# A change to a kernel

A Trainium2 kernel in Tile. Each change is traced through the code before it is run; then its result is given, and at the end why.

## The inputs

From the reference program:

~~~python
D_MODEL = 1024
BATCH = 1
SEQ = 256
DEPTH = 2
CTX_LEN = 256
GRID_W = 64
N_MIXERS = 2
N_HEADS = 16
N_KV_HEADS = 4
HEAD_DIM = D_MODEL // N_HEADS
KV_GROUP = N_HEADS // N_KV_HEADS
ROPE_PAIRS_PER_AXIS = HEAD_DIM // 4
ROPE_THETA = 10000.0
Q_BLOCK = 128
CONV_WIDTH = 31
CONV_PAD = CONV_WIDTH // 2
D_FF = (((8 * D_MODEL + 2) // 3 + 255) // 256) * 256
N_CONV_LAYERS = (DEPTH + N_MIXERS - 1) // N_MIXERS
N_ATTN_LAYERS = DEPTH // N_MIXERS
N_MOD = 6
EPS = 1e-6
HEAD_DIM_2 = 64
ROPE_DIMS = HEAD_DIM_2 // 4
ROPE_THETA_2 = 500000.0
CONV_W = 3
CONV_WIDTH_2 = 512
DIFF_HEADS = 4
DIFF_V_DIM = 2 * HEAD_DIM_2
NSA_HEADS = 8
NSA_GROUPS = 2
NSA_HPG = NSA_HEADS // NSA_GROUPS
CMP_BLOCK = 32
CMP_STRIDE = 16
SEL_BLOCK = 64
SEL_TOPK = 16
N_LOCAL_SEL = 2
WINDOW = 512
PHI_HIDDEN = 128
BRANCH_WIDTH = 512
N_BRANCHES = 3
D_FF_2 = 2816
ALPHA = (2 * DEPTH) ** 0.25
BETA = (8 * DEPTH) ** -0.25
LN_EPS = 1e-5
NEG = -1e30
BIG = 1e30
D_IN = sum(COL_SIZES)
def setup_inputs(seed=0):
    out = dict(first_inputs(seed))
    for name, value in second_inputs(seed + 1).items():
        if name != "x":
            out[name + "_2"] = value
    return out
def setup_inputs(seed=0):
    import zlib
    import numpy as np
    out = dict(_drawn_inputs(seed))
    spreads = {}
    factors = {'conv_b_pw1': 8.0,
     'conv_b_dw': 7.356,
     'conv_ln_b': 8.0,
     'conv_b_pw2': 6.771,
     'attn_q_g': 8.0,
     'attn_k_g': 8.0,
     'diff_subln_2': 8.0,
     'nsa_cmp_pos_2': 7.119,
     'ffn_conv_b_2': 6.073}
    for name, (base, spread) in spreads.items():
        noise = np.random.default_rng([zlib.crc32(name.encode()), seed]).standard_normal(out[name].shape)
        drawn = base * np.exp(spread * noise) if base else spread * noise
        out[name] = __import__('jax').numpy.asarray(drawn.astype(out[name].dtype))
    for name, factor in factors.items():
        out[name] = (out[name] * factor).astype(out[name].dtype)
    return out
~~~

## The kernel

This version passes the check below. Parts that the changes do not touch are left out, as marked.

~~~python
import math
from contextlib import ExitStack
from heapq import heappop, heappush
import numpy as np
import concourse.bass as bass
import concourse.tile as tile
from concourse import mybir
F32 = mybir.dt.float32
F32R = mybir.dt.float32r
BF16 = mybir.dt.bfloat16
I32 = mybir.dt.int32
AF = mybir.ActivationFunctionType
ALU = mybir.AluOpType
AX = mybir.AxisListType
PSUM = bass.MemoryType.PSUM
D = 1024
T = 256
# ... lines 18 to 51 left out
def plan():
# ... lines 53 to 111 left out
    for l in range(2):
# ... lines 113 to 123 left out
        vv = np.concatenate([kv(3, 0), kv(3, 1), kv(5, 0), kv(5, 1)])
# ... lines 125 to 297 left out
    def rearrange(self, pattern, **sizes):
        return self._to(lambda x: x.rearrange(pattern, **sizes), _rearrange(self.idx, pattern, sizes))
# ... lines 300 to 322 left out
        self.whole = tag.space == "psum"
# ... lines 324 to 332 left out
        self.tiles, self.next = [], 0
# ... lines 334 to 337 left out
        self.before, self.over = [], [[] for _ in range(bufs)]
# ... lines 339 to 348 left out
class Pool:
# ... lines 350 to 358 left out
    def tile(self, shape, dtype, tag=None, bufs=1, name=None):
        tag = tag or name
        if self.kind == "psum":
            width, space = 512, "psum"
        else:
            width = math.prod(shape[1:]) // (2 if dtype == BF16 else 1)
            space = "plain"
            if self.kind == "early":
                space = "early"
            elif dtype == F32R:
                space = "round" if self.kind == "all" else "late"
        g = self.tags.get(tag)
        if g is None:
            g = self.tags[tag] = Tag(self, space, width, bufs)
        assert g.space == space
        g.width = max(g.width, width)
        t = Tile(g, shape, dtype)
        g.tiles.append(t)
        return t.view()
# ... lines 378 to 384 left out
class Recorder:
# ... lines 386 to 397 left out
    def record(self, lane, name, a, k):
# ... lines 399 to 401 left out
        if name == "dma_start":
            o.eng = "SP"
            if self.queue:
                if self.queue is not True:
# ... lines 406 to 410 left out
        for x, w in o.acc:
            t, m = x.t, x.mask()
            keep = []
            for p, pm, pw in t.seen:
                if (w or pw) and pm & m and p is not o:
                    o.preds[p.i] = p
                if not (w and not (pm & ~m)) or p is o:
# ... lines 418 to 420 left out
            if not t.ops or t.ops[-1] is not o:
# ... lines 422 to 425 left out
    def cost(self, eng, name, a, k, o):
        out = a[0]
        n = math.prod(out.shape[1:]) if isinstance(out, View) else 0
        src = [x for x, w in o.acc if not w]
        ptr = sum(1 for x in src if math.prod(x.shape[1:]) == 1 and n > 1)
# ... lines 431 to 440 left out
                return c * (out.shape[0] / 128 + 0.02) if "tile_position" in k else c
            return max(107, n * 0.4167 + 3)
        if eng == "ACT":
            m = math.prod(src[0].shape[1:])
            o.act = ACT_SETS.get(a[2]) if name == "activation" else None
            nb = sum(1 for x in src[1:])
            return (50 if src[0].t.whole else 93) + 0.8333 * m + 93 * nb + (93 if "accum_out" in k else 0)
        if eng == "POOL":
# ... lines 449 to 452 left out
            if len(src) == 1:
# ... lines 454 to 456 left out
            return 69 + 6.25 * n
        if name in ("reduce_max", "reduce_sum"):
# ... lines 459 to 465 stand in the diff
        done = []
        for p in self.pools:
# ... lines 468 to 496 left out
    def place(self, space, off, width):
        if space == "psum":
            return self.banks[off // 512][:, :]
        return self.areas[space][:, off:off + width]
    def schedule(self):
# ... lines 502 to 507 left out
        for o in reversed(ops):
# ... lines 509 to 511 left out
            if o.eng == "PE":
                if nxt is not None:
# ... lines 514 to 518 left out
        for n in range(ROUNDS):
            t = self.forward()
            if best is None or t < best[0]:
# ... lines 522 to 530 left out
    def shift(self):
# ... lines 532 to 548 left out
        while left:
            best = None
            for e in ENGINES:
# ... lines 552 to 557 left out
                if best is None or t < best[0]:
# ... lines 559 to 712 left out
    def emit(self, tc, fill):
        real = lambda x: x.place() if isinstance(x, View) else x
        with ExitStack() as es:
# ... lines 716 to 718 left out
            self.banks = [b.tile([128, 512], F32, name=f"bank{i}") for i in range(self.height["psum"] // 512)]
# ... lines 720 to 723 left out
            for o in sorted(self.order, key=lambda o: (o.start, o.i)):
                while fills and fills[-1][0] <= o.start:
                    _, b, n = fills.pop()
                    for _ in range(n):
                        self.nc.tensor.matmul(self.banks[b][:, :128], *map(real, fill), start=True, stop=True)
                if early and any(x.t.tag.space == "late" for x, _ in o.acc):
# ... lines 730 to 742 left out
class Stream:
# ... lines 744 to 746 left out
    def next(self, label, t=None):
# ... lines 748 to 755 left out
        return Chunk([self.split(t[:, c:min(c + HALF, cols)]) for c in range(0, cols, HALF)])
    def split(self, src):
        n = src.shape[1]
        hi, lo = (self.pool.tile([128, HALF], F32R, tag=g, bufs=self.nsp) for g in ("hi", "lo"))
        self.nc.scalar.copy(hi[:, :n], src)
        self.nc.vector.tensor_sub(lo[:, :n], src, hi[:, :n].bitcast(F32))
        return hi, lo
class Kern:
    def __init__(self, nc, tc, I, out, dbg=None, stop=None):
        self.nc, self.tc, self.I, self.out = Recorder(nc), tc, I, out
# ... lines 766 to 778 left out
    def bank(self, tag, name=None):
# ... lines 780 to 792 left out
    def mm3(self, out, wh, wl, xh, xl, start, stop):
        mm = self.nc.tensor.matmul
        mm(out, wh, xh, start=start, stop=False)
        mm(out, wh, xl, start=False, stop=False)
        mm(out, wl, xh, start=False, stop=stop)
    def mm_late(self, terms):
        mm = self.nc.tensor.matmul
# ... lines 800 to 802 left out
        for o, wh, _, _, xl, _, last in terms:
            mm(o, wh, xl, start=False, stop=last)
    def split(self, hi, lo, src, scale=None):
        if scale is None:
            self.nc.scalar.copy(hi, src)
            self.nc.vector.tensor_sub(lo, src, hi.bitcast(F32))
# ... lines 809 to 814 stand in the diff
        return (lambda k: self.ah[:, v, k, :]), (lambda k: self.al[:, v, k, :])
    def kouter(self, label, nch, acts, banks):
        ah, al = acts
        nm = 2 * len(banks)
        last = 2 * nch - 1
        for c in range(nch):
            w = self.ws.next(label(c))
            term = lambda kk, m: (banks[m // 2][:, (m % 2) * T:(m % 2) * T + T], *w.hl((kk * nm + m) * 128, 128),
                                  ah(2 * c + kk), al(2 * c + kk), c + kk + m % 2 == 0, 2 * c + kk == last and m % 2 == 1)
            if c == nch - 1:
                for m in range(nm):
                    for kk in range(2):
                        self.mm3(*term(kk, m))
            else:
                self.mm_late([term(kk, m) for kk in range(2) for m in range(nm)])
    def pair(self, label, acts, n=T, tag="mm"):
        ah, al = acts
# ... lines 832 to 837 left out
        self.mm_late([(outs[m], *w.hl((k * 2 + m) * 128, 128), ah(k), al(k), k == 0 and (n == 512 or m == 0),
                       k == KT - 1 and (n == 512 or m == 1)) for k in range(KT) for m in range(2)])
        return outs if n == 512 else b
    def pairs_skewed(self, labels):
# ... lines 842 to 845 left out
        for v in range(2):
            ah, al = self.act(v)
            for w, o in zip(ws, outs):
                self.mm_late([(o[m][:, v * T:v * T + T], *w.hl((k * 2 + m) * 128, 128), ah(k), al(k), k == 0 and v == 0,
                               k == KT - 1 and v == 1) for k in range(KT) for m in range(2)])
        return outs
    def rsqrt(self, src, scale, eps, y=None):
        nc = self.nc
        n = src.shape[-1]
        if y is None:
            y = self.sc.tile([128, 8], F32, tag="rs", bufs=4, name="rs")[:, :n]
        nc.vector.tensor_scalar(y, src, scale, eps, op0=ALU.mult, op1=ALU.add)
# ... lines 858 to 864 left out
    def feature_means(self, tiles, tag):
        nc, banks = self.nc, []
        for k, xs in enumerate(tiles):
            n = xs[0].shape[-1]
            per = 512 // n
            for q, x in enumerate(xs):
                if q // per == len(banks):
                    banks.append(self.bank(tag, "part"))
                c, j = q % per * n, 32 * (k % 4)
                nc.tensor.matmul(banks[q // per][j:j + 32, c:c + n], self.cst("ones"), x, start=(k < 4 and c == 0),
                                 stop=(k >= 4 and (q % per == per - 1 or q == len(xs) - 1)), tile_position=(0, j))
        nq, nt = len(xs), n // 128
        parts = []
        for i, b in enumerate(banks):
            w = min(nq - i * per, per) * n
            s = (self.s512 if w > T else self.s256)("part")
            nc.scalar.copy(s[:, :w], b[:, :w])
            parts += [s[:, c:c + 128] for c in range(0, w, 128)]
        b = self.bank(tag, "means")
        for i, s in enumerate(parts):
            nc.tensor.matmul(b[:, i:i + 1], s, self.cst("mean"), start=(i == 0), stop=(i == nq * nt - 1))
# ... lines 886 to 897 left out
    def mod_steps(self, l, g, tag):
# ... lines 899 to 908 left out
        nc.scalar.copy(s, b)
# ... lines 910 to 913 left out
        for v in range(2):
            src = t.rearrange("p (i j r) -> p j i r", i=4, j=4)[:, :, :, v]
            nc.vector.tensor_add(self.mod[l][:, v, g * 16:(g + 1) * 16].rearrange("p (j i) -> p j i", j=4), src, bm)
# ... lines 917 to 935 left out
    def modulate(self, v, AB, tag, r=None):
        nc = self.nc
        if r is None:
# ... lines 939 to 941 left out
    def modulate_tile(self, v, k, AB, r):
        nc, (A, B) = self.nc, AB
        t, hi, b = self.s256("mt"), self.ah[:, v, k], B[:, v, k:k + 1]
        nc.vector.scalar_tensor_tensor(t, self.xs[:, v, k], A[:, v, k:k + 1], r, op0=ALU.mult, op1=ALU.mult)
        nc.scalar.activation(hi, t, AF.Identity, bias=b)
        nc.vector.scalar_tensor_tensor(self.al[:, v, k], t, b, hi.bitcast(F32), op0=ALU.add, op1=ALU.subtract)
# ... lines 948 to 959 left out
    def first_products(self, up, places):
# ... lines 961 to 1003 left out
        banks = [self.bank("acc", "pw1") for _ in range(4)] + [self.bank("mm", "pw1") for _ in range(2)]
# ... lines 1005 to 1026 left out
    def layer0(self):
        nc, tc, xs = self.nc, self.tc, self.xs
        with ExitStack() as es:
# ... lines 1030 to 1033 left out
            with nc.tile_pool("l0c", "early") as up:
# ... lines 1035 to 1106 left out
                for v in range(2):
                    banks = [self.bank("acc") for _ in range(4)]
# ... lines 1109 to 1116 left out
            with nc.tile_pool("l0h") as hp:
# ... lines 1118 to 1138 left out
                for n, (lo_, hi_) in enumerate(L0_PARTS):
                    while done < min(hi_ + 1, FT):
# ... lines 1141 to 1156 left out
                        place(lo_ + NS)
                    nk = hi_ - lo_
                    last = hi_ == FT
                    for v in range(2 if last else 1):
                        for c in range(2):
                            w_ = self.ws.next(("down0", n, v, c))
                            if not last:
                                for m in range(4):
                                    b = self.bank("acc")
                                    for k in range(nk):
                                        sl = (lo_ + k) % NS
                                        self.mm3(b, *w_.hl((k * 4 + m) * 128, 128), hh[:, sl, :], hl[:, sl, :],
                                                 k == 0, k == nk - 1)
                                    o = y[:, 4 * c + m].rearrange("p a b -> p (a b)")
                                    if n == 0:
                                        nc.scalar.copy(o, b)
                                    else:
                                        nc.vector.tensor_add(o, o, b)
                            else:
                                for i in range(2):
                                    b = self.bank("acc")
                                    for m in range(2):
                                        for k in range(nk):
                                            sl = (lo_ + k) % NS
                                            self.mm3(b[:, m * T:m * T + T], *w_.hl((k * 4 + 2 * i + m) * 128, 128),
# ... lines 1182 to 1198 left out
    def column_sums_(self, sums):
        nc = self.nc
        th, tl = sums
        two = lambda name: self.s512(name).rearrange("p (a b) -> p a b", a=2)
        for c in range(2):
            parts = lambda v, k: [x[:, v, 4 * k + 2 * c:4 * k + 2 * c + 2, :] for x in (self.ah, self.al)]
# ... lines 1205 to 1219 left out
            self.split(*out(0), t1)
            t2 = less1(b22, t1, "t2")
            self.split(*out(1), t2)
            self.split(*out(2), less(b22, b12, "t3"))
            self.split(*parts(1, 0), less1(b21, t2, "t4"))
    def winograd(self, label, pool, sums):
# ... lines 1226 to 1231 left out
        wa = self.ws.split(w[:, :HALF])
        nc.vector.tensor_add(s1, a21, a22)
        nc.vector.tensor_sub(s2, s1, a11)
        ws = self.ws.split(p)
        nc.vector.tensor_sub(s3, a11, a21)
        nc.vector.tensor_sub(s4, a12, s2)
        wt = self.ws.split(q)
        wb = self.ws.split(w[:, 3 * 512:])
        b = lambda v, k: [x[:, v, 4 * k:4 * k + 4, :] for x in (self.ah, self.al)]
        t = lambda i: [x[:, i] for x in sums]
        def product(bank, ws, i, xs, first=False, last=False):
            for k in range(4):
                c = 512 * i + 128 * k
                self.mm3(bank[:, :T], ws[0][:, c:c + 128], ws[1][:, c:c + 128], xs[0][:, k], xs[1][:, k],
                         first and k == 0, last and k == 3)
        w, za, zb = (self.s512(n) for n in ("w", "za", "zb"))
        x, y = slice(0, T), slice(T, 2 * T)
        two = lambda z: z.rearrange("p (a b) -> p a b", a=2)
        def products(*terms):
            bank = self.bank("mm")
            for i, (wt, c, xs) in enumerate(terms):
                for k in range(4):
                    o = 512 * c + 128 * k
                    self.mm3(bank[:, i * T:i * T + T], wt[0][:, o:o + 128], wt[1][:, o:o + 128], xs[0][:, k], xs[1][:, k],
# ... lines 1256 to 1258 left out
        nc.scalar.copy(w, o)
# ... lines 1260 to 1281 left out
    def layer1(self):
        nc, tc, xs = self.nc, self.tc, self.xs
        with ExitStack() as es:
# ... lines 1285 to 1292 stand in the diff
                b, s = self.bank("tp", "hss"), self.s512("sq")
                nc.scalar.activation(s, src, AF.Square)
                for t in range(4):
# ... lines 1296 to 1298 left out
            def normed(src, g, name):
                y = head_rms(src)
                b, ye = self.bank("tp", "hr"), self.s512("ye")
                nc.scalar.copy(ye.rearrange("p (a b) -> p a b", a=8), y[:, :, None].to_broadcast([128, 8, 64]))
# ... lines 1303 to 1306 left out
                nc.scalar.mul(q, src, g)
                nc.vector.tensor_mul(q, q, b)
                return q
            def rope(q, n2):
                t = self.s512("rp")[:, :n2 * T]
                q3, t3 = (x.rearrange("p (a b) -> p a b", a=n2) for x in (q[:, :n2 * T], t))
                nc.vector.stream_shuffle(t, q[:, :n2 * T], PAIR_AX)
                bc = lambda c: self.cst(c)[:, None, :].to_broadcast([128, n2, T])
                nc.vector.tensor_mul(t3, t3, bc("s_ax"))
                nc.gpsimd.tensor_mul(q3, q3, bc("c_ax"))
                nc.gpsimd.tensor_add(q3, q3, t3)
            qs = [self.pair(("wq", c), self.act(), tag="acc") for c in range(4)]
            ks = self.pair(("wk",), self.act(0, 512), 512)
            rq = p.tile([128, 4, 8], F32, name="rq")
            def q_part(i):
                head_rms(qs[i], rq[:, i])
                q = self.s512("qn")
# ... lines 1324 to 1334 stand in the diff
            for i in range(1, 4):
                q_part(i)
            w = self.ws.next(("wv",))
            vb = [self.bank("mm", "v") for _ in range(2)]
            for t in range(4):
                o = vb[t // 2][:, (t % 2) * T:(t % 2) * T + T]
                for k in range(KT):
# ... lines 1342 to 1359 stand in the diff
                r_ = rq[:, i // 2, c:c + 1]
                nc.vector.reduce_max(sm[:, 0:1], b, axis=AX.X, negate=True)
                nc.vector.tensor_mul(sm[:, 0:1], sm[:, 0:1], r_)
                nc.scalar.activation(E, b.rearrange("p (a b) -> p a b", a=2), AF.Exp, bias=sm[:, 0:1], scale=r_,
                                     accum_out=sm[:, 1:2])
                nc.vector.reciprocal(sm[:, 1:2], sm[:, 1:2])
                nc.vector.tensor_scalar_mul(E, E, sm[:, 1:2])
                return E
            def trans(E):
                b = self.bank("tp", "tp")
# ... lines 1370 to 1376 stand in the diff
                for k in range(4):
                    for h in range(2):
                        c = i // 4 * 128 + 64 * h
                        nc.tensor.matmul(b[64 * h:64 * h + 64, :T], vv[:, k, c:c + 64], P[:, h, k // 2, k % 2],
                                         start=(k == 0), stop=(k == 3), tile_position=(0, 64 * h))
                self.split(oh[:, i, :], ol[:, i, :], b[:, :T])
            def wo(c):
                w = self.ws.next(("wo", c))
                for kk, m in [(kk, m) for m in range(8) for kk in range(2)]:
                    k, b = 2 * c + kk, kk * 8 + m
                    self.mm3(ob[m // 2][:, (m % 2) * T:(m % 2) * T + T], *w.hl(b * 128, 128), oh[:, k, :], ol[:, k, :],
                             k == 0 and m % 2 == 0, k == 7 and m % 2 == 1)
            steps = [(i, h, qt) for i in range(8) for h in range(2) for qt in range(2)]
            pend = []
            def finish():
                E, i, h, qt = pend.pop(0)
                trans(E)
                if (h, qt) == (1, 1):
# ... lines 1395 to 1406 left out
            self.split(hx[:, 1, :, T:], lx[:, 1, :, T:], B[:, 0, :, None].to_broadcast([128, 8, 2]))
            for k in range(KT):
                x, h, a = xs[:, 0, k], self.ah[:, 1, k], A[:, 0, k:k + 1]
                nc.scalar.activation(h, x, AF.Copy, scale=a)
                nc.vector.scalar_tensor_tensor(self.al[:, 1, k], x, a, h.bitcast(F32), op0=ALU.mult, op1=ALU.subtract)
# ... lines 1412 to 1414 left out
            nc.scalar.copy(r_, r)
        with ExitStack() as es:
# ... lines 1417 to 1420 left out
            banks = [self.bank("acc", "d1") for _ in range(4)]
# ... lines 1422 to 1435 left out
            self.updown(up_, ("down", 1), banks)
            self.resid(self.halves(banks), 0, self.mod_g(1, 1), "tp", True)
            for k in range(KT):
                self.split(self.ah[:, 0, k], self.al[:, 0, k], xs[:, 0, k])
        self.dump("x3", xs[:, 0])
    def hsplit(self, p, h):
        hh = p.tile([128, T], F32R, tag="hh", bufs=8, name="hh")
        hl = p.tile([128, T], F32R, tag="hl", bufs=8, name="hl")
        self.split(hh, hl, h)
        return hh, hl
    def updown(self, up_, label, banks):
        hs = {}
        def down(c):
            w = self.ws.next(label + (c,))
            last = c == FT // 2 - 1
            if last:
                order = [(kk, m) for m in range(8) for kk in range(2)]
            else:
                order = [(kk, m) for kk in range(2) for m in range(8)]
            for kk, m in order:
                k, b = 2 * c + kk, kk * 8 + m
                self.mm3(banks[m // 2][:, (m % 2) * T:(m % 2) * T + T], *w.hl(b * 128, 128), hs[k][0], hs[k][1],
# ... lines 1458 to 1463 left out
    def ln_resid(self, banks, g, b, tag, tag2, last=False, fold=False):
        nc, xs = self.nc, self.xs
        (hx, lx), h1, l1 = self.ax, self.ah[:, 1], self.al[:, 1]
        if fold:
            for i, c in enumerate((g, b)):
                self.split(hx[:, 1, :, T + i], lx[:, 1, :, T + i], c(0, KT))
        def sums():
            for k, y in enumerate(self.halves(banks)):
# ... lines 1472 to 1474 left out
                if fold:
                    nc.scalar.activation(h1[:, k], x, AF.Copy, scale=g(k))
# ... lines 1477 to 1479 left out
        if fold:
            m = xs[:, 1, 0]
            nc.scalar.copy(m, mean)
            mean = m
        for k in range(KT):
# ... lines 1485 to 1488 left out
            if last:
                o = self.s256("fin")
                nc.scalar.activation(o, t, AF.Identity, bias=b(k), scale=g(k))
                nc.sync.dma_start(self.out[:, k, :], o)
            else:
                nc.scalar.activation(self.ah[:, 0, k], t, AF.Identity, bias=b(k), scale=g(k))
                nc.vector.tensor_scalar(x, t, g(k), b(k), op0=ALU.mult, op1=ALU.add)
                nc.vector.tensor_sub(self.al[:, 0, k], x, self.ah[:, 0, k].bitcast(F32))
# ... lines 1497 to 1509 left out
    def folded_norm(self, label, tag, mean, r):
        nc, res, s = self.nc, [], self.s512("ft")
        for m, (o, c) in enumerate(self.folded(label, tag)):
# ... lines 1513 to 1515 left out
            nc.scalar.activation(t, t, AF.Identity, bias=c[:, 1:2], scale=-1.0)
        return s
    def mixing(self, l):
        nc, tc, xs, cp = self.nc, self.tc, self.xs, self.cp
        ah, al = self.ah, self.al
        mm = nc.tensor.matmul
        act = self.act()
        two = lambda x: x.rearrange("p (a b) -> p a b", a=2)
        with ExitStack() as es:
# ... lines 1525 to 1541 stand in the diff
                nc.vector.stream_shuffle(t, src, PAIR_PT)
                bc = lambda c: self.cst(c)[:, None, :].to_broadcast([128, 2, T])
# ... lines 1544 to 1559 stand in the diff
                for kk in range(4):
                    for t in range(2):
                        k = 4 * c + kk
# ... lines 1563 to 1576 stand in the diff
            ct = cf[:, :1632].rearrange("p (a b c) -> p a b c", a=2, b=3)
            mg = xs[:, 1]
            tg = [mg, None, None]
            yah, yal = (p.tile([128, 4, T], F32R, name=n) for n in ("yah", "yal"))
            ybh, ybl = ah[:, 1, 0:4], al[:, 1, 0:4]
            ych, ycl = ah[:, 1, 4:8], al[:, 1, 4:8]
# ... lines 1583 to 1592 stand in the diff
                    nc.gpsimd.tensor_copy(ct[:, i, 2, 0:32], self.v("pos", (l * 2 + i) * 32, 32))
                b = self.pair(("kcvc", l), act)
                q, t = self.s256("kc"), self.s256("kcr")
                nc.scalar.copy(q, b[:, :T])
# ... lines 1597 to 1600 left out
                for i, x in enumerate((q, b[:, T:])):
                    for g in range(2):
                        s = x[64 * g:64 * g + 64]
                        nc.scalar.copy(ct[0:64, i, g, 0:T], s)
                        nc.vector.tensor_copy(ct[64:128, i, g, 0:T - 1], s[:, 1:])
            def f_ng():
# ... lines 1607 to 1609 left out
                self.split(wr[:, 0], wr[:, 1], wg[:, :192])
                b = self.bank("mm", "ng")
                for k in range(KT):
                    self.mm3(b[:24, :T], wr[:, 0, k * 24:k * 24 + 24], wr[:, 1, k * 24:k * 24 + 24], act[0](k), act[1](k),
                             k == 0, k == KT - 1)
                gf = self.s256("gf")
                nc.scalar.activation(gf[:24], b[:24, :T], AF.Tanh, scale=0.5)
                b = self.bank("tp", "ngt")
                for qt in range(2):
                    nc.tensor.transpose(b[:, qt * 24:qt * 24 + 24], gf[:24, qt * 128:qt * 128 + 128],
                                        self.cst("ident")[:24, :24])
                nc.vector.tensor_scalar(gts.rearrange("p a b -> p (a b)"), b[:, :48], 0.5, 0.5, op0=ALU.mult, op1=ALU.add)
            def f_phi():
# ... lines 1623 to 1636 left out
                nc.scalar.copy(s[:, :128], b[:, :128])
# ... lines 1638 to 1640 left out
                nc.vector.tensor_copy(pb, b3[:, :, 34])
                for i in range(2):
                    nc.scalar.activation(hid[:, i, :], b3[:, i, :32], AF.Gelu, bias=pb[:, i:i + 1])
# ... lines 1644 to 1652 stand in the diff
                nc.vector.tensor_copy(vc[:15], b[:15, :128])
            def f_acv(j):
                if j == 0:
# ... lines 1656 to 1658 left out
                nc.scalar.copy(s, b[:, :T])
# ... lines 1660 to 1665 left out
            def f_ab(j):
# ... lines 1667 to 1669 left out
                self.split(yah[:, 2 * j:2 * j + 2, :], yal[:, 2 * j:2 * j + 2, :], two(s))
                if j == 1:
                    self.dump(f"ya{l}", yah)
            def f_mg(i, j):
                if tg[i] is None:
                    tg[i] = big([128, 8, T], F32, f"b{i}", f"tg{i}")
                b = self.pair(("mg", l, i, j), act)
                nc.scalar.activation(tg[i][:, 2 * j:2 * j + 2, :], two(b), AF.Tanh, scale=0.5)
            def f_br(i, c, yh, yl):
                w = self.ws.next(("br", l, i, c))
                for mp in range(2):
                    b = self.bank("mm", "br")
                    for k in range(4):
                        for m in range(2):
                            self.mm3(b[:, m * T:m * T + T], *w.hl((mp * 8 + k * 2 + m) * 128, 128), yh[:, k, :], yl[:, k, :],
                                     k == 0 and m == 0, k == 3 and m == 1)
                    s = slice(4 * c + 2 * mp, 4 * c + 2 * mp + 2)
                    t, o = tg[i][:, s, :], mg[:, s, :]
                    nc.vector.scalar_tensor_tensor(t, t, 1.0, two(b), op0=ALU.add, op1=ALU.mult)
                    if i > 0:
                        nc.gpsimd.tensor_add(o, o, t)
# ... lines 1691 to 1705 stand in the diff
                        nc.vector.tensor_tensor_reduce(e, S[:, qt * T:qt * T + n], self.cst("mask")[:, T - n:], -1.0, 3e38,
                                                       ALU.add, ALU.min, sm[:, 0, c:c + 1])
                        nc.scalar.activation(e, e, AF.Exp, bias=sm[:, 0, c:c + 1], scale=-1.0,
                                             accum_out=sm[:, 1, c:c + 1])
                    Es.append(E)
                nc.vector.reciprocal(sm[:, 1, :], sm[:, 1, :])
                return Es, sm[:, 1, :]
            def trans(E):
# ... lines 1714 to 1722 stand in the diff
                    nc.vector.tensor_scalar_mul(e0, e0, r[:, qt:qt + 1])
                    nc.vector.scalar_tensor_tensor(e0, e1, r[:, 2 + qt:3 + qt], e0, op0=ALU.mult, op1=ALU.add)
                return Es[0]
            dd = xs[:, 1, 0:4]
            def diff_b(h, E):
                trans(E)
                b = self.bank("tp", "do")
                for k in range(2):
                    mm(b[:, 128 * k:T], dv[:, k, h * 128:h * 128 + 128], E[:, 256 * k:256 + 128 * k], start=(k == 0), stop=(k == 1))
                nc.scalar.copy(dd[:, h, :], b[:, :T])
            def diff_norm():
# ... lines 1734 to 1741 left out
                for i in range(2):
                    c, s = self.bank("tp", "dr"), self.s512("yb")
                    self.spread(c, y[:, 4 * i:4 * i + 4])
                    nc.vector.scalar_tensor_tensor(two(s), dd[:, 2 * i:2 * i + 2, :], self.subl[:, l:l + 1], two(c),
# ... lines 1746 to 1752 stand in the diff
                    for qt in range(2):
                        e = part(Es[h], qt)
                        nc.vector.tensor_scalar_mul(e, e, r[:, 2 * h + qt:2 * h + qt + 1])
                return Es
            def cmp_a():
                E = q_.tile([128, 2, 2, 4, 16], F32, name="Ec")
                st = q_.tile([128, 2, 2, 4], F32, name="stc")
# ... lines 1760 to 1769 stand in the diff
                    nc.vector.tensor_add(e, S5[:, :, :, h, :], bc("cmask"))
                    nc.vector.reduce_max(st[:, h], e, axis=AX.X)
                    nc.vector.tensor_sub(e, e, st[:, h][:, :, :, None].to_broadcast([128, 2, 4, 16]))
# ... lines 1773 to 1779 left out
                return E
            state = {}
            def nsa_b(i, w, Es):
# ... lines 1783 to 1785 left out
                for h in range(2):
                    trans(Es[h])
                for k in range(2):
                    for h in range(2):
                        r = slice(64 * h, 64 * h + 64)
                        mm(b[r, 128 * k:], vs[:, k, w, r], Es[h][:, 256 * k:256 + 128 * k], start=(w == 0 and k == 0), stop=False,
                           tile_position=(0, 64 * h))
                if w == 1:
                    c = self.bank("tp", "ct")
                    for h in range(2):
                        for qt in range(2):
# ... lines 1797 to 1803 stand in the diff
                if w == 1:
                    self.split(ych[:, i, :], ycl[:, i, :], b)
            fill = [lambda: f_nq(0), lambda: f_nq(1), f_kskw, f_kcvc, f_ng]
# ... lines 1807 to 1811 left out
            work = [(lambda h=h: diff_a(h), lambda E, h=h: diff_b(h, E), 1) for h in range(4)]
            for i in range(4):
                for w in range(2):
                    work.append((lambda i=i, w=w: nsa_a(i, w), lambda E, i=i, w=w: nsa_b(i, w, E), 2))
            nf, tot = len(fill), sum(x[2] for x in work)
            prev, fi, cum = None, 0, 0
            for n, (a, b, wt) in enumerate(work):
# ... lines 1819 to 1829 left out
                E = a()
# ... lines 1831 to 1833 left out
                if prev is not None:
                    prev[0](prev[1])
                prev = (b, E)
# ... lines 1837 to 1843 left out
            banks = [self.bank("acc", "w_o") for _ in range(4)]
            self.kouter(lambda c: ("w_o", l, c), 4, act, banks)
            self.stats = self.ln_resid(banks, lambda k, n=1: self.v("ln1_g", l * 8 + k, n), lambda k, n=1: self.v("ln1_b", l * 8 + k, n),
                                       "tp", "acc", fold=True)
        self.dump(f"xm{l}", xs[:, 0])
    def conv_ffn(self, l):
        nc, tc = self.nc, self.tc
        with ExitStack() as es:
# ... lines 1852 to 1855 left out
            banks = [self.bank("acc", "d2") for _ in range(4)]
            def up_(j):
                b = first[j] if j < FOLD else self.pair(("up2", l, j), self.act())
                o = self.s512("cf")
                for m in range(2):
# ... lines 1861 to 1863 left out
                    nc.scalar.activation(c, ps, AF.Identity, bias=self.v("fcb", l * 44 + f), scale=w(2))
# ... lines 1865 to 1876 left out
            self.updown(up_, ("down2", l), banks)
            self.stats = self.ln_resid(banks, lambda k, n=1: self.v("ln2_g", l * 8 + k, n),
# ... lines 1879 to 1885 left out
    def trace(self):
        nc, I = self.nc, self.I
        with ExitStack() as es:
# ... lines 1889 to 1899 left out
            self.ax = [cp.tile([128, 2, 8, T + 2], F32R, name=n) for n in ("ah", "al")]
            self.ah, self.al = (x[:, :, :, :T] for x in self.ax)
# ... lines 1902 to 1906 left out
            nc.scalar.activation(self.csil[:, :, 0:2], self.v("cc", 0, 16).rearrange("p (a b) -> p a b", a=8), AF.Silu)
# ... lines 1908 to 1913 left out
    def lam(self):
# ... lines 1915 to 1918 left out
        src = self.I["lamv"]
        nc.sync.dma_start(lv, bass.AP(tensor=src.tensor, offset=src.offset, ap=[[0, 128], [1, 512]]))
# ... lines 1921 to 1931 left out
def kernel(**inputs):
# ... lines 1933 to 1936 left out
    I = {n: nc.dram_tensor(n, a.shape, mybir.dt.from_np(a.dtype), kind="ExternalInput").ap() for n, a in arrays.items()}
# ... lines 1938 to 1943 left out
~~~

## The check

Each version is built for the chip and then run in the instruction-level simulator with its race detector on. The run must end, and the outputs must be finite and agree with the reference within bounds. A version can fail by a data race, a semaphore race, a deadlock, NaN or inf, wrong values, a read of memory that it has not written, or a refusal by the build. The simulator fills memory that was never written with NaN and refuses most reads of bytes that still belong to an earlier tile. Tile gives a tile its slot at its first write; tiles of one tag take their slots in the order in which the code first writes them, while other ready work may be reordered; a deadlock over slots is found when the kernel is built.

## Change 1, to the kernel above

~~~diff
--- before.py
+++ after.py
@@ -459,7 +459,7 @@
             return 65 + 1.0417 * math.prod(src[0].shape[1:])
         if len(src) - ptr >= 2:
             return 68 + 1.0417 * n + 61 * ptr
-        return 67 + 0.52 * n + 62 * ptr
+        return 67 + (1.0417 if any(x.t.whole for x in src) else 0.52) * n + 62 * ptr
     def lay(self):
         self.height = dict.fromkeys(SPACES, 0)
         end = self.tick()
@@ -809,6 +809,19 @@
         else:
             self.nc.scalar.mul(hi, src, scale)
             self.nc.vector.scalar_tensor_tensor(lo, src, scale, hi.bitcast(F32), op0=ALU.mult, op1=ALU.subtract)
+    def split_queries(self, q, src, scale=None):
+        for h in range(2):
+            r, o = slice(64 * h, 64 * h + 64), slice(64 - 64 * h, 128 - 64 * h)
+            self.split(q[r, h], q[o, h], src[r], scale)
+    def split_keys(self, k, kl, src, half=None):
+        for h in range(2) if half is None else [half]:
+            r, o = slice(64 * h, 64 * h + 64), slice(64 - 64 * h, 128 - 64 * h)
+            self.split(k[r, h], kl[r], src[r])
+            self.nc.scalar.copy(k[o, h], src[r])
+    def mm_heads(self, out, h, q, k, kl, start, stop):
+        r = slice(64 * h, 64 * h + 64)
+        self.nc.tensor.matmul(out, q, k, start=start, stop=False)
+        self.nc.tensor.matmul(out, q[r], kl[r], start=False, stop=stop)
     def act(self, v=0, n=T):
         if n == 2 * T:
             return (lambda k: self.ah[:, :, k, :]), (lambda k: self.al[:, :, k, :])
@@ -1285,8 +1298,9 @@
             self.ps = es.enter_context(self.psum(acc=4, mm=2, tp=2))
             self.ring(es, "l1")
             p = es.enter_context(nc.tile_pool("l1"))
-            qh, ql = (p.tile([128, 8, T], F32R, name=n) for n in ("qh", "ql"))
-            kh, kl = (p.tile([128, 2, 512], F32R, name=n) for n in ("kh", "kl"))
+            qq = p.tile([128, 8, 2, T], F32R, name="qq")
+            kk = p.tile([128, 2, 2, 512], F32R, name="kk")
+            kl = p.tile([128, 2, 512], F32R, name="kl")
             vv = p.tile([128, 4, T], F32, name="vv")
             Et = p.tile([128, 2, 8, T], F32, name="Et")
             def head_rms(src, y=None):
@@ -1324,11 +1338,11 @@
                 nc.scalar.mul(q, qs[i], self.v("q_g"))
                 rope(q, 2)
                 q3 = q.rearrange("p (a b) -> p a b", a=2)
-                self.split(qh[:, 2 * i:2 * i + 2, :], ql[:, 2 * i:2 * i + 2, :], q3, 0.125)
+                self.split_queries(qq[:, 2 * i:2 * i + 2].rearrange("p i h t -> p h i t"), q3, 0.125)
             def k_part(m):
                 q = normed(ks[m], self.v("k_g"), "kn")
                 rope(q, 1)
-                self.split(kh[:, m, :], kl[:, m, :], q)
+                self.split_keys(kk[:, m], kl[:, m], q)
             q_part(0)
             k_part(0)
             k_part(1)
@@ -1342,18 +1356,16 @@
                     self.mm3(o, self.ah[:, t // 2, k, t % 2 * 128:t % 2 * 128 + 128], self.al[:, t // 2, k, t % 2 * 128:t % 2 * 128 + 128],
                              *w.hl(k * T, T), k == 0, k == KT - 1)
             for t in range(2):
-                nc.vector.tensor_copy(vv[:, 2 * t:2 * t + 2, :], vb[t].rearrange("p (a b) -> p a b", a=2))
+                nc.scalar.copy(vv[:, 2 * t:2 * t + 2, :], vb[t].rearrange("p (a b) -> p a b", a=2))
             for _ in range(L1_RAW):
                 next(self.mods)
             G, AB = self.mod_g(1, 0), self.mod_ab(1, 1)
             ob = [self.bank("acc", "o1") for _ in range(4)]
-            oh, ol = qh, ql
+            oh, ol = qq[:, :, 0], qq[:, :, 1]
             def scores(i, h, qt):
                 kvp = i // 4
                 b = self.bank("mm", "sc")
-                r = slice(64 * h, 64 * h + 64)
-                qs = slice(qt * 128, qt * 128 + 128)
-                self.mm3(b, qh[r, i, qs], ql[r, i, qs], kh[r, kvp, :], kl[r, kvp, :], True, True)
+                self.mm_heads(b, h, qq[:, i, h, qt * 128:qt * 128 + 128], kk[:, kvp, h], kl[:, kvp], True, True)
                 E = Et[:, i % 2, 4 * h + 2 * qt:4 * h + 2 * qt + 2]
                 sm = p.tile([128, 2], F32, tag="sm", bufs=6, name="sm")
                 c = 4 * (i % 2) + 2 * qt + h
@@ -1370,7 +1382,7 @@
                 for k in range(4):
                     nc.tensor.transpose(b[:, k * 128:k * 128 + 128], E[:, k // 2, k % 2 * 128:k % 2 * 128 + 128],
                                         self.cst("ident"))
-                nc.vector.tensor_copy(E, b.rearrange("p (a b) -> p a b", a=2))
+                nc.scalar.copy(E, b.rearrange("p (a b) -> p a b", a=2))
             def pv(i):
                 b = self.bank("tp", "pv")
                 P = Et[:, i % 2].rearrange("p (h t c) (d q) -> p h c d t q", h=2, t=2, d=2)
@@ -1525,17 +1537,18 @@
             self.ps = es.enter_context(self.psum(acc=4, mm=2, tp=2))
             self.ring(es, "mix")
             p = es.enter_context(nc.tile_pool("mix"))
-            nqh, nql = (p.tile([128, 4, T], F32R, name=n) for n in ("nqh", "nql"))
-            ksh, ksl = (p.tile([128, 2, T], F32R, name=n) for n in ("ksh", "ksl"))
+            dq, dk = (x[:, 1].rearrange("p (i h) t -> p i h t", i=4) for x in (ah, al))
+            nq, ks = (p.tile([128, n, 2, T], F32R, name=x) for x, n in (("nq", 4), ("ks", 2)))
+            dkl, ksl = (p.tile([128, n, T], F32R, name=x) for x, n in (("dkl", 4), ("ksl", 2)))
             dv = xs[:, 1, 4:8].rearrange("p (a b) c -> p a (b c)", a=2)
             vs = p.tile([128, 2, 2, 128], F32, name="vs")
-            kch, kcl = (p.tile([128, 32], F32R, name=n) for n in ("kch", "kcl"))
+            kc, kcl = (p.tile([128, 2, 16], F32R, name=n) for n in ("kc", "kcl"))
             vc = p.tile([16, 128], F32, name="vc")
             gts = p.tile([128, 2, 24], F32, name="gts")
             z = self.s256("z")
             nc.gpsimd.memset(z, 0.0)
-            for t in (kch, kcl):
-                nc.gpsimd.tensor_copy(t, z[:, :32])
+            for t in (kc, kcl):
+                nc.gpsimd.tensor_copy(t, z[:, :32].rearrange("p (a b) -> p a b", a=2))
             def rope(src, outs):
                 q, t = self.s512("q"), self.s512("rp")
                 nc.scalar.copy(q, src)
@@ -1544,16 +1557,22 @@
                 nc.vector.tensor_mul(two(t), two(t), bc("s_pt"))
                 nc.gpsimd.tensor_mul(two(q), two(q), bc("c_pt"))
                 outs(two(q), two(t))
-            def to_split(h, lo_, scale=None):
+            def queries(x):
                 def f(q, t):
                     nc.gpsimd.tensor_add(q, q, t)
-                    self.split(h, lo_, q, scale)
+                    self.split_queries(x.rearrange("p i h t -> p h i t"), q, 0.125)
+                return f
+            def keys(x, xl):
+                def f(q, t):
+                    nc.gpsimd.tensor_add(q, q, t)
+                    self.split_keys(x.rearrange("p i h t -> p h i t"), xl, q)
                 return f
             banks = [self.folded_norm(("dk", l), "tp", *self.stats)] if l else []
             banks += [self.bank("acc", "dkdq") for _ in range(4 - l)]
             self.kouter(lambda c: ("dkdq", l, c), 4, act, banks[l:])
             for i in (0, 2, 1, 3):
-                rope(banks[i], to_split(ah[:, 1, 2 * i:2 * i + 2], al[:, 1, 2 * i:2 * i + 2], None if i < 2 else 0.125))
+                j = slice(2 * (i % 2), 2 * (i % 2) + 2)
+                rope(banks[i], keys(dk[:, j], dkl[:, j]) if i < 2 else queries(dq[:, j]))
             bs = [self.bank("mm", "dv") for _ in range(2)]
             for c in range(2):
                 w = self.ws.next(("dv", l, c))
@@ -1563,14 +1582,14 @@
                         self.mm3(bs[t], ah[:, 0, k, t * 128:t * 128 + 128], al[:, 0, k, t * 128:t * 128 + 128],
                                  *w.hl(kk * 512, 512), k == 0, k == KT - 1)
             for t in range(2):
-                nc.vector.tensor_copy(dv[:, t, :], bs[t])
+                nc.scalar.copy(dv[:, t, :], bs[t])
             w = self.ws.next(("vv", l))
             b = self.bank("mm", "vv")
             for k in range(KT):
                 for t in range(2):
                     self.mm3(b[:, t * T:t * T + T], ah[:, 0, k, t * 128:t * 128 + 128], al[:, 0, k, t * 128:t * 128 + 128],
                              *w.hl(k * T, T), k == 0 and t == 0, k == KT - 1 and t == 1)
-            nc.vector.tensor_copy(vs, b.rearrange("p (t w d) -> p t w d", t=2, w=2))
+            nc.scalar.copy(vs, b.rearrange("p (t w d) -> p t w d", t=2, w=2))
             q_ = es.enter_context(nc.tile_pool("att"))
             big = lambda shape, dt, tag, name: q_.tile(shape, dt, tag=tag, bufs=1, name=name)
             cf = big([128, 1904], F32, "b1", "ct")
@@ -1583,10 +1602,10 @@
             ac = [None]
             def f_nq(i):
                 b = self.pair((f"nq{i}", l), act)
-                rope(b, to_split(nqh[:, 2 * i:2 * i + 2, :], nql[:, 2 * i:2 * i + 2, :], 0.125))
+                rope(b, queries(nq[:, 2 * i:2 * i + 2]))
             def f_kskw():
                 b = self.pair(("kskw", l), act)
-                rope(b, to_split(ksh, ksl))
+                rope(b, keys(ks, ksl))
             def f_kcvc():
                 nc.gpsimd.memset(cf, 0.0)
                 for i in range(2):
@@ -1644,9 +1663,8 @@
                 b = self.bank("tp", "kcb")
                 mm(b[:, :15], w2[:, 64:192], hid[:, 0, 0:15], start=True, stop=False)
                 mm(b[:, :15], w2[:, 0:128], hid[:, 0, 17:32], start=False, stop=True)
-                for g in range(2):
-                    r = slice(64 * g, 64 * g + 64)
-                    self.split(kch[r, 16 * g:16 * g + 15], kcl[r, 16 * g:16 * g + 15], b[r, :15])
+                for h in range(2):
+                    self.split_keys(kc[:, :, :15], kcl[:, h, :15], b[:, :15], h)
                 b = self.bank("tp", "vcb")
                 for g in range(2):
                     mm(b[:15, g * 64:g * 64 + 64], hid[:, 1, g * 17:g * 17 + 15], w2[:, 192:], start=True, stop=True)
@@ -1691,15 +1709,13 @@
                     if i == 2:
                         self.split(ah[:, 0, s], al[:, 0, s], o, 0.5)
             part = lambda E, qt: E[:, 128 * qt:128 + 256 * qt]
-            def sc_exp(qh, ql, kh, kl):
+            def sc_exp(q, k, kl):
                 Es = []
                 sm = p.tile([128, 2, 4], F32, tag="sm", bufs=6, name="sm")
                 for h in range(2):
-                    r = slice(64 * h, 64 * h + 64)
                     S = self.bank("acc", "S")
                     for qt in range(2):
-                        qs = slice(qt * 128, qt * 128 + 128)
-                        self.mm3(S[:, qt * T:qt * T + T], qh[r, qs], ql[r, qs], kh[r], kl[r], qt == 0, qt == 1)
+                        self.mm_heads(S[:, qt * T:qt * T + T], h, q[:, h, qt * 128:qt * 128 + 128], k[:, h], kl, qt == 0, qt == 1)
                     E = q_.tile([128, 384], F32, tag="E", bufs=4, name="E")
                     for qt in range(2):
                         c, n, e = 2 * h + qt, 128 * (qt + 1), part(E, qt)
@@ -1714,9 +1730,9 @@
                 b = self.bank("tp", "tp")
                 for i in range(0, 384, 128):
                     nc.tensor.transpose(b[:, i:i + 128], E[:, i:i + 128], self.cst("ident"))
-                nc.vector.tensor_copy(E, b[:, :384])
+                nc.scalar.copy(E, b[:, :384])
             def diff_a(h):
-                Es, r = sc_exp(ah[:, 1, 4 + h], al[:, 1, 4 + h], ah[:, 1, h], al[:, 1, h])
+                Es, r = sc_exp(dq[:, h], dk[:, h], dkl[:, h])
                 nc.vector.tensor_scalar_mul(r[:, 2:4], r[:, 2:4], self.nlam[:, l:l + 1])
                 for qt in range(2):
                     e0, e1 = part(Es[0], qt), part(Es[1], qt)
@@ -1746,7 +1762,7 @@
                                                    op0=ALU.mult, op1=ALU.mult)
                     self.split(ybh[:, 2 * i:2 * i + 2, :], ybl[:, 2 * i:2 * i + 2, :], two(s))
             def nsa_a(i, w):
-                Es, r = sc_exp(nqh[:, i, :], nql[:, i, :], ksh[:, w, :], ksl[:, w, :])
+                Es, r = sc_exp(nq[:, i], ks[:, w], ksl[:, w])
                 for h in range(2):
                     hd = i + 4 * h
                     nc.vector.tensor_mul(r[:, 2 * h:2 * h + 2], r[:, 2 * h:2 * h + 2], gts[:, :, hd * 3 + 1 + w])
@@ -1760,10 +1776,12 @@
                 S = self.bank("acc", "cS")
                 S5 = S[:, :256].rearrange("p (a b h c) -> p a b h c", a=2, b=4, h=2)
                 for qt in range(2):
-                    qs = slice(qt * 128, qt * 128 + 128)
                     for i in range(4):
-                        o = S[:, (qt * 4 + i) * 32:(qt * 4 + i) * 32 + 32]
-                        self.mm3(o, nqh[:, i, qs], nql[:, i, qs], kch, kcl, qt == 0 and i == 0, qt == 1 and i == 3)
+                        for h in range(2):
+                            o = (qt * 8 + i * 2 + h) * 16
+                            for k in (kc, kcl):
+                                mm(S[:, o:o + 16], nq[:, i, h, qt * 128:qt * 128 + 128], k[:, h],
+                                   start=qt == i == h == 0 and k is kc, stop=qt == 1 and i == 3 and h == 1 and k is kcl)
                 for h in range(2):
                     bc = lambda c: two(self.cst(c))[:, :, None, :].to_broadcast([128, 2, 4, 16])
                     e = E[:, h]
@@ -1797,7 +1815,7 @@
                             nc.tensor.transpose(c[:16, h * T + qt * 128:h * T + qt * 128 + 128], state["Ec"][:, h, qt, i, :],
                                                 self.cst("ident"))
                     cc = self.s512("cc")
-                    nc.vector.tensor_copy(cc[:16], c[:16, :])
+                    nc.scalar.copy(cc[:16], c[:16, :])
                     for h in range(2):
                         r = slice(64 * h, 64 * h + 64)
                         mm(b[r], vc[:15, r], cc[:15, h * T:h * T + T], start=False, stop=True, tile_position=(0, 64 * h))
~~~

### Trace

1. Hunks in order.
 - `cost`: DVE estimate is 1.0417 per element when a source has `t.whole`.
 - New helpers `split_queries`, `split_keys`, `mm_heads`: half-partition slices of query and key tiles.
 - `layer1`: `qh/ql` become `qq [128,8,2,T]`, `kh` becomes `kk [128,2,2,512]`, and `kl` stays.
 - `q_part`, `k_part`: use the new splits.
 - `vv` copy moves to ScalarE; `oh, ol` alias `qq`; `scores` uses `mm_heads` into tag `mm`; the `trans` copy moves to ScalarE.
 - `mixing`: `dq`/`dk` in `ah[:,1]`/`al[:,1]`; new `nq, ks, dkl, kc`; `kcl` and the zeroing reshaped.
 - `queries`/`keys` replace `to_split`; dkdq loop re-indexed; `dv`, `vs` copies move.
 - `f_nq`, `f_kskw`, `f_phi`, `sc_exp`, `diff_a`, `nsa_a`, `cmp_a` follow the layout; `trans` and `cc` copies move.

2. Cost. `src[0].t.whole` is already read in the ACT branch, so the attribute exists on a view's tile. The number changes only the recorder's estimated times; recorded predecessors still come from `t.seen` and masks. This can move emission, not a data dependence.

3. `split_queries`, `q_part(0)`. `qq[:, 0:2].rearrange("p i h t -> p h i t")` is [128,2,2,256]. At h=0, r=0:64 and o=64:128; at h=1, r=64:128 and o=0:64. `self.split(q[r, h], q[o, h], src[r], scale)` puts the rounded scaled value on r and the residual on o, each [64,2,256], from `q3[r]` of the same shape. In `scalar_tensor_tensor(lo, src, scale, hi.bitcast(F32)...)` both SBUF inputs start at partition 64h. Does that meet the Trainium skill's hang condition for VectorE? That condition needs two SBUF inputs in different start quadrants; here they agree. Only the output starts elsewhere, which at most makes an instruction held. Passing lines such as `ct[64:128, i, g, 0:T - 1]` from `x[64 * g:64 * g + 64]` already shift partitions on VectorE, and the `ct[0:64]` copy shifts on ScalarE. Every partition of `qq[:, i, h]` is written: half hi, half lo.

4. `split_keys`, `k_part(m)`. `kk[:, m]` is [128,2,512], `q` is [128,512]. For h=0: `k[0:64,0]`=hi, `kl[0:64]`=lo, `k[64:128,0]`=a second rounded copy of the same source rows. h=1 mirrors it. Thus `kl[:, m]` is full on 128 rows after both trips, and `kk[:, m, h]` holds hi twice.

5. `mm_heads` algebra. The first matmul contracts 128 rows: on r, q_hi·k_hi; on o, q_lo·k_hi. The rows of o in q and k carry the same feature order, since both are shifted by 64. The second contracts r only: q_hi·k_lo. The sum equals the three terms of `mm3`. Layer 1, h=1: `q[r]` and `kl[r]` both start at partition 64, output is [128,512], one 2 KiB bank. `scores` passes start=True, stop=True: first opens, second closes.

6. Does mixing a 128-row and a 64-row matmul in one bank risk a PSUM collision? The Trainium skill's PSUM page measures the collision for different row tiles of one tiling mode. Here the full matmul occupies every row group, including 64–127, so the half-row one has no disjoint rows on which to run beside it. The same page says MATMULs start and complete in program order. The h=0 and h=1 half-row matmuls go to separate banks as allocated (`S` per h; `b` per score), and a reused bank is written only after the earlier result's readers.

7. `sc_exp`, h=0. qt=0 writes S[:, 0:256] with start=True, then accumulates; qt=1 writes S[:, 256:512] with start=False on cleared bits, so it overwrites, then accumulates and stops. h=1 takes a new `acc` bank. `k[:, h]` for `dk[:, 3]` is [128,256], `kl` is [128,256]; shapes match the 256-column output.

8. Aliasing of `oh, ol = qq[:, :, 0], qq[:, :, 1]`. `pv(i)` writes `qq[:, i, 0]` and `[i, 1]`. Are queries of i still needed? `finish` reaches the `(1, 1)` branch after E of (i,1,1), so all four `scores(i,…)` are recorded earlier. Head i+1, perhaps already scored, is another slice. The split writes all 128 partitions, which `wo` reads.

9. dkdq indices. i=0: keys into `dk[:, 0:2]`, `dkl[:, 0:2]`; i=2: `dq[:, 0:2]`; i=1: `dk[:, 2:4]`; i=3: `dq[:, 2:4]`. Banks 0,1 were keys and 2,3 queries before, so heads agree, and only queries get 0.125. For l=1 bank 0 is the folded result, which reads the old `ah[:,1]`; it is recorded before the ropes, so those writes follow its reads.

10. Overlap with `ybh/ybl` (0:4 of `ah`/`al[:,1]`) and `ych/ycl` (4:8). Now `dq[:, 3]` occupies `ah[:,1,6:8]` and `dk[:, 3]` occupies `al[:,1,6:8]`. `diff_norm` needs all four `dd[:, h]`, hence all `diff_a`. `nsa_b(0,1)` splits into `ych[:,0]` only after the four diff work items are recorded, because `work` lists them first. The recorder keeps write-after-read by mask; low parts of dk lie in `dkl`, outside the overlap.

11. Compressed keys. `z[:, :32]` as [128,2,16] zeroes all of `kc` and `kcl`. `split_keys(kc[:, :, :15], kcl[:, h, :15], b[:, :15], h)` fills kc on both halves, kcl on r only; kcl on o stays zero, column 15 stays zero. Its subtraction has one PSUM input. In `cmp_a`, qt=0,i=0,h=0 gives o=0; qt=0,i=3,h=1 gives o=112; qt=1,i=3,h=1 gives o=240, ending at 256. Old offset (qt·4+i)·32+16h is identical, so S5's `(a b h c)` holds. `kcl` over 128 rows adds q_lo·0 on o. Only the very first matmul starts the bank; the other column groups overwrite cleared bits; stop is set only at o=240 with `kcl`.

12. Moved copies. `vv`, `dv`, `vs`, both `trans` and `cc` are fp32 PSUM to SBUF with unchanged shapes; ScalarE may read PSUM. `cc[:16]` reads only `c[:16, :]`, which the transposes fill.

13. Space. Layer 1: qq equals qh+ql; kk adds 1024 words, 4 KiB per partition. Mixing: dkl adds 1024 words and `ks` plus `ksl` adds 512 (1536 against 1024), 6 KiB. `kc` plus `kcl` is 64 words as before. The area totals depend on lines left out; no total can be formed.

14. Names. `kk` in `wo` is local to that function, and `f_kcvc` uses "kc" only as a name string. Printed uses of the old names are replaced.

15. Weighing. No wrong slice, unwritten byte or unordered overwrite came out. The riskiest new access is the 64-row matmul accumulating in the 128-row matmul's bank, closed by shared row groups and in-order MATMULs. The remaining doubt is the 6 KiB of growth against an unprinted total. The forecast is that the version passes.

Verdict before the run: it passes the check (chance of passing: 83 in 100).

### Result

The version passed the check.

## Why change 1 passed

A near version failed with a data race:

~~~text
PsumBankConflict: PSUM bank conflict (core 0): PE WRITE(bank3_66) and the earlier PE WRITE(bank3_66) both use PSUM bank 3, partitions 0-31, and nothing orders them: the earlier instruction is PE instruction #7098 and engine PE is only synchronized with PE instructions through #7078. PSUM collision: two Tensor Engine matmuls from different row tiles (stationary operands at SBUF partitions 0 and 64, tiling mode 64x128) write the same PSUM bank quadrant (partitions 0-127 and 0-127) without ordering. The PE array runs different row tiles of one tiling mode concurrently; on trn2 this is NRT error 1004 (PSUM_COLLISION) at 4 or more fp32 columns per matmul and silently wrong sums at 1-2 columns.
[cut]
~~~

From that version to this one:

~~~diff
--- before.py
+++ after.py
@@ -814,6 +814,6 @@
             r, o = slice(64 * h, 64 * h + 64), slice(64 - 64 * h, 128 - 64 * h)
             self.split(q[r, h], q[o, h], src[r], scale)
-    def split_keys(self, k, kl, src):
-        for h in range(2):
+    def split_keys(self, k, kl, src, half=None):
+        for h in range(2) if half is None else [half]:
             r, o = slice(64 * h, 64 * h + 64), slice(64 - 64 * h, 128 - 64 * h)
             self.split(k[r, h], kl[r], src[r])
@@ -1543,11 +1543,11 @@
             dv = xs[:, 1, 4:8].rearrange("p (a b) c -> p a (b c)", a=2)
             vs = p.tile([128, 2, 2, 128], F32, name="vs")
-            kc, kcl = p.tile([128, 2, 16], F32R, name="kc"), p.tile([128, 16], F32R, name="kcl")
+            kc, kcl = (p.tile([128, 2, 16], F32R, name=n) for n in ("kc", "kcl"))
             vc = p.tile([16, 128], F32, name="vc")
             gts = p.tile([128, 2, 24], F32, name="gts")
             z = self.s256("z")
             nc.gpsimd.memset(z, 0.0)
-            nc.gpsimd.tensor_copy(kc, z[:, :32].rearrange("p (a b) -> p a b", a=2))
-            nc.gpsimd.tensor_copy(kcl, z[:, :16])
+            for t in (kc, kcl):
+                nc.gpsimd.tensor_copy(t, z[:, :32].rearrange("p (a b) -> p a b", a=2))
             def rope(src, outs):
                 q, t = self.s512("q"), self.s512("rp")
@@ -1664,5 +1664,6 @@
                 mm(b[:, :15], w2[:, 64:192], hid[:, 0, 0:15], start=True, stop=False)
                 mm(b[:, :15], w2[:, 0:128], hid[:, 0, 17:32], start=False, stop=True)
-                self.split_keys(kc[:, :, :15], kcl[:, :15], b[:, :15])
+                for h in range(2):
+                    self.split_keys(kc[:, :, :15], kcl[:, h, :15], b[:, :15], h)
                 b = self.bank("tp", "vcb")
                 for g in range(2):
@@ -1779,6 +1780,7 @@
                         for h in range(2):
                             o = (qt * 8 + i * 2 + h) * 16
-                            self.mm_heads(S[:, o:o + 16], h, nq[:, i, h, qt * 128:qt * 128 + 128], kc[:, h], kcl,
-                                          qt == i == h == 0, qt == 1 and i == 3 and h == 1)
+                            for k in (kc, kcl):
+                                mm(S[:, o:o + 16], nq[:, i, h, qt * 128:qt * 128 + 128], k[:, h],
+                                   start=qt == i == h == 0 and k is kc, stop=qt == 1 and i == 3 and h == 1 and k is kcl)
                 for h in range(2):
                     bc = lambda c: two(self.cst(c))[:, :, None, :].to_broadcast([128, 2, 4, 16])
~~~

The place most easily broken is `cmp_a`, where both heads h=0 and h=1 write one bank `S`. The passing code loops `for k in (kc, kcl)` with stationary `nq[:, i, h, ...]` and moving `k[:, h]`. Every matmul there therefore uses all 128 rows and no row tile is formed. The sum stays right because `kcl` is zeroed whole and filled only on head h's rows, so q_lo meets zeros.

The near version called `mm_heads` there. Its second matmul uses `q[r]`, starting at partition 0 for h=0 and 64 for h=1, into the same bank. The message reports PE writes to one bank with stationary operands at partitions 0 and 64, mode 64x128. It names no source lines, but the only matmuls that differ between the two versions are those of `cmp_a`.

The deciding rule is in the message and on the Trainium skill's PSUM page: different row tiles of one tiling mode may not write one bank × quadrant at the same time, and software must order them. `sc_exp` keeps `mm_heads` safely: it takes `S = self.bank("acc", "S")` inside `for h in range(2)`, so one allocation of a bank sees the half-row matmuls of one head only, and the next allocation of that bank is written after the readers of the earlier `S`. `scores` likewise takes a bank per call. Whether the full-row matmuls in the near version's stream would have kept the pair apart on a chip was not run.

The trace in hindsight. The forecast was right, but its closing reason was only partly so. Step 6 held the deciding fact for `scores` and `sc_exp`: the half-row matmuls "go to separate banks" as allocated, with the readers between two uses of one bank. Step 11 noted that `kcl` runs "over 128 rows" in `cmp_a`, but did not link that to row tiles.

Step 15 is incomplete rather than false: "closed by shared row groups and in-order MATMULs" speaks of a 64-row matmul against the 128-row one of its bank, a pair that the message does not report. It leaves out two half-row matmuls of different heads in one bank. The near version also had full-row matmuls and PE program order, and was refused for such a pair; what closes that risk is one head's half-row matmuls per bank allocation in `mm_heads` callers, with readers between two uses of a bank, and full rows in `cmp_a`.

Steps 8 and 9 rested partly on left-out lines (the `pv` call, `folded`). The pass settles the 6 KiB space doubt of step 13 for the build.

To carry over. When matmuls are cut to half the contraction rows, list for every caller which row tiles write each PSUM bank. Two different row tiles of one tiling mode in one bank × quadrant need an explicit ordering, and queue order or a full-row matmul in the stream did not satisfy the checker here.
